# A change to a kernel

A Trainium2 kernel in raw Bass. Each change is traced through the code before it is run; then its result is given, and at the end why.

## The inputs

From the reference program:

~~~python
D_MODEL = 1024
BATCH = 1
SEQ = 256
DEPTH = 2
MIX_WIDTH = D_MODEL
GDN_HEADS = 4
GDN_HEAD_DIM = 128
GDN_WIDTH = GDN_HEADS * GDN_HEAD_DIM
GDN_CONV = 4
GDN_CHUNK = 64
NSA_HEADS = 8
NSA_KV_HEADS = 2
NSA_HEAD_DIM = 64
NSA_WIDTH = NSA_HEADS * NSA_HEAD_DIM
NSA_KV_WIDTH = NSA_KV_HEADS * NSA_HEAD_DIM
CMP_LEN = 32
CMP_STRIDE = 16
CMP_HIDDEN = 2 * NSA_HEAD_DIM
SEL_BLOCK = 64
N_SELECT = 16
WINDOW = 512
Q_BLOCK = 128
ROPE_THETA = 500000.0
ROT_DIM = NSA_HEAD_DIM // 4
D_FF = 2816
N_ADA = 9
NORM_EPS = 1e-6
IN_SIZES = (3 * GDN_WIDTH, GDN_WIDTH, GDN_HEADS, GDN_HEADS,
            NSA_WIDTH, NSA_KV_WIDTH, NSA_KV_WIDTH, NSA_KV_WIDTH,
            NSA_KV_WIDTH, NSA_KV_WIDTH, NSA_KV_WIDTH, 3 * NSA_HEADS)
IN_WIDTH = sum(IN_SIZES)
N_MIXERS = 2
N_META = 16
BLOCK = 128
EPS = 1e-6
NEG_INF = -1e30
FOX_HEADS = 16
FOX_HEAD_DIM = D_MODEL // FOX_HEADS
FOX_IN = 3 * D_MODEL + FOX_HEADS
FOX_FORGET_BIAS = 2.0
HG_HEADS = 8
HG_KEY_DIM = 128
N_GROUPS = 4
TOP_K = 2
def setup_inputs(seed=0):
    out = dict(first_inputs(seed))
    for name, value in second_inputs(seed + 1).items():
        if name != "x":
            out[name + "_2"] = value
    return out
def setup_inputs(seed=0):
    import zlib
    import numpy as np
    out = dict(_drawn_inputs(seed))
    spreads = {}
    factors = {'norm_g': 2.789,
     'gdn_norm_g': 5.031,
     'cmp_pe_k': 4.696,
     'nsa_norm_g': 4.081,
     'fox_norm_2': 3.613,
     'fox_b_f_2': 2.75,
     'fox_q_norm_2': 4.021,
     'fox_k_norm_2': 7.068,
     'hg_norm_2': 3.996,
     'hg_b_f_2': 64.0,
     'hg_lb_logits_2': 2.976,
     'hg_o_norm_2': 14.468,
     'moe_b_grp_2': 23.765,
     'moe_b_rt_2': 16.221,
     'moe_norm_2': 6.003}
    for name, (base, spread) in spreads.items():
        noise = np.random.default_rng([zlib.crc32(name.encode()), seed]).standard_normal(out[name].shape)
        drawn = base * np.exp(spread * noise) if base else spread * noise
        out[name] = jnp.asarray(drawn.astype(out[name].dtype))
    for name, factor in factors.items():
        out[name] = (out[name] * factor).astype(out[name].dtype)
    return out
~~~

## The kernel

This version passes the check below. Parts that the changes do not touch are left out, as marked.

~~~python
import itertools
from contextlib import ExitStack
import numpy as np
import concourse.bass as bass
from concourse import mybir
P = 128
D = 1024
KC = D // P
T1 = 256
META = 16
T2 = T1 + META
DEPTH = 2
# ... lines 13 to 17 left out
W = 64
SLOTS = 2 * T2
# ... lines 20 to 25 left out
RING = 8
# ... lines 27 to 29 left out
KT2 = ((0, META), (META, P), (META + P, P))
# ... lines 31 to 33 left out
HI_RING = 6
# ... lines 35 to 45 left out
CONST, NCONST = layout([("ident", P), ("ones", P), ("invf", 1), ("eps", 1), ("upper", P), ("negrow", T2), ("strict", P),
# ... lines 47 to 55 left out
def stage_list():
    out = [("ada", 0, 0, ADA_FIRST)]
    for l in range(DEPTH):
        out += [("ffn", l, 0), ("mix", l), ("ffn", l, 1)]
    return out + [("final",), ("fox",), ("moe", 0), ("hg",), ("moe", 1)]
# ... lines 61 to 76 left out
    first = MIX_FIRST[l] + sum(MIX_ADA[l][:p])
    return range(first, first + MIX_ADA[l][p]) if p < 6 else ()
def share_slab(l, i, step):
    return 2 + 3 * step + share_past(l, i, step) + (3 if step + 1 < FFN_STEPS else 1)
# ... lines 81 to 86 stand in the diff
        if st[0] == "ada":
            out += [("ada", st[1], s) for s in range(st[2], st[3])]
        elif st[0] == "ffn":
            out += [("gate", st[1], st[2], 0, "pe"), ("up", st[1], st[2], 0, "pe")]
            for s in range(FFN_STEPS):
# ... lines 92 to 95 left out
                out += [("ada", layer, i) for i in range(lo, hi)]
        elif st[0] == "mix":
            for p, i in enumerate(MIX_ORDER):
                out += [("cmpw", st[1], s, "pe") for s in range(2)] if p == 8 else []
                out += [("mixin", st[1], i, "pe")] + [("ada", st[1], n) for n in mix_share(st[1], p)]
# ... lines 101 to 106 left out
        elif st[0] == "moe":
# ... lines 108 to 117 left out
HG_CUT = META + P
# ... lines 119 to 126 left out
def fox_work(n):
    return [(w[0], int(w[1:])) for w in FOX_FILL.get(n, ())]
# ... lines 129 to 138 left out
def releases(plan):
    count = dict(up_done=0, y_done=0, ada_sum=0, proj_done=0, xu=0, xd=0)
    out = []
    for s in plan:
# ... lines 143 to 152 left out
        elif s[0] == "edown":
            name, n = "xd", 1
# ... lines 155 to 161 left out
        elif s[0] == "ada":
# ... lines 163 to 168 left out
def slab_jobs(s):
    return {"mixin": (2, 2, 3, 3, 2, 2, 6, 6, 2, 2, 2, 3, 3, 2), "cmpw": (1, 4), "mixout": (18, 2, 2, 2), "foxout": (10, 2, 2, 2), "hgout": (10, 2, 2, 2),
            "foxin": (2,) * 8 + (3,) * 4,
            "hgin": (2,) * 8 + (3,) * 4 + (2,) * 4}.get(s[0], (2,) * 4)[s[-2]]
def stage_jobs(st):
# ... lines 174 to 195 left out
    elif st[0] == "hg":
        out += [("hq", c, c // 2, c % 2 * P, "act") for c in range(2 * KC)]
        value = lambda t: [("hv", (i, t), 8 + i, 0, "act") for i in range(4)]
        gate = lambda c0: [("hgate", c, 12 + c // 2, c % 2 * P, "act") for c in range(c0, c0 + 4)]
        out += value(0) + value(1) + gate(0) + value(2) + gate(4)
# ... lines 201 to 204 left out
def job_table(stages):
    jobs, read, n = [], [], {"act": 0, "dve": 0}
    for st in stages:
        for j in stage_jobs(st):
            n[j[4]] += 1
            jobs.append(j)
            read.append(("proj_" + j[4], n[j[4]]))
    return jobs, read
def norm_bank(stages, q):
    return 0 if stages[q - 1][0] in ("ada", "ffn") else 7
def x_written(stages):
    out, steps, jobs, dve_jobs, h = [("x_in", 16)], 0, 0, 0, 0
    for st in stages:
        h += KC if st[0] != "ada" else 0
        if st[0] == "ffn":
            steps += FFN_STEPS
            out.append(("y_added", KC * (steps // FFN_STEPS)))
        elif st[0] == "moe":
            out.append(("moe_x", MOE_ADDS * (st[1] + 1)))
        elif st[0] in ("mix", "fox", "hg"):
# ... lines 225 to 235 left out
def slab_array(s, a):
    k = s[0]
    part = lambda w, i, at=0: rows(w[:, at + i * COLS:at + (i + 1) * COLS], KC)
    if k == "ada":
# ... lines 240 to 270 left out
def vec_pack(a):
    two = lambda v: np.concatenate([v, v]).reshape(P, 1)
    conv = a["gdn_conv_w"].reshape(DEPTH * 4 * 12, P)
    parts = {
        "c": cols(a["c"][0], KC), "ada_b": cols(a["ada_b"], DEPTH * NADA), "norm_g": cols(a["norm_g"], DEPTH * 3 * KC),
        "final_g": cols(a["final_norm_g"], KC), "conv": conv.T, "gdn_g": a["gdn_norm_g"].T,
        "nsa_g": np.concatenate([two(a["nsa_norm_g"][l]) for l in range(DEPTH)], axis=1),
        "fox_g": cols(a["fox_norm_2"], KC), "qg": two(a["fox_q_norm_2"][0]), "kg": two(a["fox_k_norm_2"][0]),
# ... lines 279 to 290 left out
def const_pack():
    r = np.arange(P)
    q, k = r[:, None], r[None, :]
    out = {"ident": np.eye(P), "ones": np.ones((P, P)), "upper": q <= k, "strict": k < q, "blk64": q // 64 == k // 64}
# ... lines 295 to 332 left out
class Marks:
# ... lines 334 to 340 left out
    def value(self, engine, key):
        return self.noted[engine][key] if self.noted else 1
def build(nc, ap, stages, marks):
    plan = slab_plan(stages)
    free, arrive = releases(plan), arrivals(plan)
    with ExitStack() as ctx:
        sb = lambda name, shape, dt=F32: ctx.enter_context(nc.sbuf_tensor(name, shape, dt))
# ... lines 348 to 355 left out
        sq = sb("sq", [P, KC, T2])
        hid = sb("hid", [P, 2, 2, T2])
# ... lines 358 to 363 left out
        ps = ctx.enter_context(nc.psum_tensor("ps", [P, 8, 512], F32))
        col = lambda name, i=0, n=1: vec[:, VEC[name][0] + i:VEC[name][0] + i + n]
        cst = lambda name, i=0, n=P: const[:, CONST[name][0] + i:CONST[name][0] + i + n]
        ident, ones, upper = cst("ident"), cst("ones"), cst("upper")
# ... lines 368 to 377 left out
        aside = [v.rearrange("p (k n) -> p k n", k=2) for v in
                 (sq.rearrange("p k n -> p (k n)")[:, 0:SLAB], view(21264, SLAB))]
        s = {n: sem(n) for n in (
            "consts", "tables_in", "x_in", "meta_in", "pos_in", "cond_ready", "cond_rows", "cond_wide", "table_ready", "act_chain", "dve_chain",
            "sq_ready", "ss_ready", "rstd_ready", "h_mul", "h_ready", "ada_sum", "w_hi", "w_lo",
            "h_hi", "h_lo",
            "up_done", "silu_done", "hid_done", "y_done", "y_added", "aside_in", "proj_done", "proj_act",
            "proj_dve", "rope_ready", "out_done", "pe_step", "act_step", "dve_step",
            "xu", "xd", "moe_x",
            *(f"{n}{l}" for l in range(2) for n in ("gb_in", "gb_ps", "gb_ready", "gated", "d_up", "d_silu", "d_hid",
                                                    "d_y", "dense_pe", "dense_act", "dense_dve",
                                                    "sparse_pe", "sparse_act", "sparse_dve")))}
        slot_loaded = [sem(f"slot{i}_loaded") for i in range(RING)]
        def slab_here(eng, i):
            slot, value = arrive[i]
            eng.wait_ge(slot_loaded[slot], value)
# ... lines 394 to 401 left out
        def _(sp):
            sp.dma_start(vec[:, 0:VEC_EARLY], ap["vec"][:, 0:VEC_EARLY]).then_inc(s["consts"], 16)
            sp.dma_start(const[:, 0:CONST_EARLY], ap["const"][:, 0:CONST_EARLY]).then_inc(s["consts"], 16)
            sp.dma_start(x[:, :, META:T2], ap["xT"].rearrange("p (k n) -> p k n", k=KC)).then_inc(s["x_in"], 16)
            def load_tables():
                sp.dma_start(x[:, :, 0:META], ap["metaT"].rearrange("p (k n) -> p k n", k=KC)).then_inc(s["meta_in"], 16)
                sp.dma_start(arena[:, 0:T1].bitcast(I32), ap["pos"]).then_inc(s["pos_in"], 16)
                sp.dma_start(vec[:, VEC_EARLY:], ap["vec"][:, VEC_EARLY:]).then_inc(s["tables_in"], 16)
                sp.dma_start(const[:, CONST_EARLY:], ap["const"][:, CONST_EARLY:]).then_inc(s["tables_in"], 16)
            def load(i):
                if i >= RING:
                    name, value = free[i - RING]
                    sp.wait_ge(s[name], value)
                if paired(plan, i):
                    name, value = free[i + 1 - RING]
                    sp.wait_ge(s[name], value)
                    both = ap["slabs"][i:i + 2].rearrange("n p w -> (n p w)").rearrange("(p w) -> p w", p=P)
                    sp.dma_start(ring[:, i % RING:i % RING + 2, :].rearrange("p n w -> p (n w)"), both)\
# ... lines 420 to 422 left out
                sp.dma_start(ring[:, i % RING, 0:w], ap["slabs"][i, :, 0:w]).then_inc(slot_loaded[i % RING], 16)
            edges = list(itertools.accumulate(len(slab_plan([st])) for st in stages))
            moe_at = {at - 6 * NE + 2 + RING: q for q, (at, st) in enumerate(zip(edges, stages)) if st[0] == "moe"}
            for i in range(len(plan)):
                if i in moe_at:
                    q = moe_at[i]
                    sp.wait_ge(s["ss_ready"], sum(r[0] != "ada" for r in stages[:q + 1]))
                    for hh in range(2):
                        sp.dma_start(aside[hh].rearrange("p k n -> p (k n)"), ap["aside"][2 * stages[q][1] + hh])\
                            .then_inc(s["aside_in"], 16)
                if not (i and paired(plan, i - 1)):
                    load(i)
# ... lines 435 to 443 stand in the diff
            def mark(ins, *key):
                marks.put(name(engine), key)
                ins.then_inc(s[name(engine)], 1)
            def await_(other, *key):
                eng.wait_ge(s[name(other)], marks.value(name(other), key))
            return mark, await_
        jobs, job_read = job_table(stages)
# ... lines 451 to 456 stand in the diff
        blocks = [slice(32 * b, 32 * b + 32) for b in range(4)]
        KCMP, HC, VCMP, CB = SMALL + 264, 11108, 11168, 11296
        VB, KBE, KD, DECT, LL, QE, TT, OT, NW, STATE, VN = (11300, 12324, 13348, 14372, 15396, 16420, 17444, 18468,
                                                           19492, 20004, 20516)
# ... lines 461 to 473 left out
        nsa_out = hid.rearrange("p a b n -> p (a b n)")[:, 0:2 * 4 * P].rearrange("p (i n) -> p i n", i=2)
# ... lines 475 to 477 left out
        def taken(eng, q, *key):
            name, value = job_read[job_at[q] + mix_jobs.index(key)]
            eng.wait_ge(s[name], value)
        before = lambda q, e: sum(j[4] == e for j in jobs[:job_at[q]])
# ... lines 482 to 522 left out
        XE, PM, PRQ, ROWS, HTOK, XS, SILE, HTE, HIDE, YSB, GE, GTMP = (2620, 3644, 5276, 5470, 6560, 9632, 14496, 15008,
# ... lines 524 to 528 left out
        POSQ, SLOT, SLQ, GATE = GBC, RT + 392, RT + 398, RT + 404
# ... lines 530 to 532 left out
        def up_at(e, k, hh):
            return (4 * e if e < 2 else 8 + 6 * (e - 2)) + 2 * k + hh
        def down_at(e, hh):
            return (6 + 6 * e if e + 1 < NE else 6 * NE - 4) + hh
# ... lines 537 to 546 left out
        def split_seq(q, st):
            return [i for i in split_slabs if slab_at[q] <= i < slab_at[q + 1]] if st[0] == "ffn" else []
        def norm_of(st):
            if st[0] == "ffn" or st[0] == "mix":
# ... lines 551 to 553 left out
            name, at = {"final": ("final_g", 0), "fox": ("fox_g", 0), "hg": ("hg_g", 0)}.get(st[0], ("moe_g", None))
# ... lines 555 to 558 left out
        def sum_slab(eng, i):
            _, l, at = plan[i]
            slab_here(eng, i)
            wt = ring[:, i % RING, :].rearrange("p (f k) -> p f k", f=2)
# ... lines 563 to 569 left out
        def _(pe):
            trip = [None]
            def w(name, value, per_trip):
                pe.wait_ge(s[name], value if trip[0] is None else trip[0] * per_trip + value)
# ... lines 574 to 577 left out
            def run_jobs(q, st, lo, hi, slab, job, rhs=h, h_at=None, behind=False):
                n = T1 if st[0] == "mix" else T2
                seen = None
                for i, (kind, idx, sl, c0, _) in list(enumerate(stage_jobs(st)))[lo:hi]:
# ... lines 582 to 592 left out
                    wt = slab_view(nth_slab(st, slab, sl))
                    if kind == "cmp":
                        wt = slab_view(nth_slab(st, slab, sl), 16)
# ... lines 596 to 631 left out
                    elif kind in ("vtok", "gba", "fv", "hv"):
# ... lines 633 to 635 left out
                        if kind == "gba":
                            wt = ring[:, nth_slab(st, slab, sl) % RING, 0:KC * 32].rearrange("p (k n) -> p k n", k=KC)
# ... lines 638 to 652 left out
            def pe_l2(q, l, idx, b):
                if idx % 2 == 0:
                    await_("act", q, "sq", idx // 2)
# ... lines 656 to 920 left out
            def hg_scan(q, st, slab, job):
# ... lines 922 to 1000 left out
                for p in range(2):
                    await_("act", q, "hosq", 1 + p)
                    for c in range(4):
                        mm = nc.tensor.matmul(ps[:, p, c * P:(c + 1) * P], ones, sq[:, 4 * p + c, HG_CUT:T2], start=True,
# ... lines 1005 to 1015 left out
            def keep_clock(b, n):
                for _ in range(n):
                    nc.tensor.matmul(bank(b, T2), ident, h[:, 0, 0:T2], start=True, stop=True)
            def unread(b, n):
                for _ in range(n):
                    nc.tensor.matmul(bank(b, T1), ident, const[:, 0:T1], start=True, stop=True)
            def sort_tokens(q, l):
# ... lines 1023 to 1025 left out
                for u in range(3):
                    un = KT2[u][1]
                    mm = nc.tensor.matmul(ps[:, 7, 0:NE], ones[0:un], m3[0:un, u], start=(u == 0), stop=(u == 2))
                mark(mm, q, "count")
                for t in range(3):
                    for u in range(t + 1):
                        un = KT2[u][1]
                        mm = nc.tensor.matmul(ps[:, 6, NE * t:NE * t + NE], (upper if u == t else ones)[0:un], m3[0:un, u],
# ... lines 1034 to 1039 left out
            def gather(q, half, mark_at, wait_at, banks, ks=range(KC)):
# ... lines 1041 to 1043 left out
                for k in ks:
                    wait_at("dve", q, "lo", 2 + 3 * (k // 4))
                    if k - ks[0] >= 4:
                        wait_at("act", q, "xs", half, k - 4)
                    for t, (at, size) in enumerate(KT2):
                        for w, rows_of in enumerate((hi, lo)):
                            mm = nc.tensor.matmul(bank(banks[(k - ks[0]) % 4], T2), rows_of[0:size, t, k * P:(k + 1) * P],
                                                  pm[0:size, t, half * T2:(half + 1) * T2], start=(t == 0 and w == 0),
                                                  stop=(t == 2 and w == 1))
                    mark_at(mm, q, "xs", half, k)
            def slot_rows(q):
                await_("dve", q, "gates")
                for t, (at, size) in enumerate(KT2):
                    for v, c in enumerate((SLQ, SLQ + 1, GATE, GATE + 1)):
                        value = view(c + 2 * t, 1)[0:size].to_broadcast([size, P])
                        mm = nc.tensor.matmul(ps[:, 4 + v, at:at + size], value, ident[0:size, 0:size],
                                              start=True, stop=True)
                return mm
            def sparse_pe(q, l, slab):
                mark2, await2 = stepper("pe", l)
                xe, hte, hide = view(XE, 2, KC, W), view(HTE, 2, 2 * P), view(HIDE, 2, 2, P)
                ysb, ge = view(YSB, 2, 512), view(GE, 2, T2)
                def up_part(e, k):
                    if k == 0:
                        await2("act", "xe", e)
                        if e >= 2:
                            await2("dve", "hte", e - 2)
                    for hh in range(2):
                        slab_here(pe, slab + up_at(e, k, hh))
                    for c in range(4):
                        for hh in range(2):
                            wt = slab_view(slab + up_at(e, k, hh), 4)
                            mm = nc.tensor.matmul(ps[W * hh:W * hh + W, e % 2, :], xe[:, e % 2, 4 * k + c], wt[:, c],
                                                  start=(k == 0 and c == 0), stop=(k == 1 and c == 3))
                    mm.then_inc(s["xu"], 1)
                def turn(e):
                    await2("dve", "hte", e)
                    if e:
                        await2("dve", "hide", e - 1)
# ... lines 1083 to 1085 left out
                def down_part(e):
                    await2("dve", "hide", e)
                    if e:
                        await2("act", "ysb", e - 1)
                    for hh in range(2):
                        if e:
                            slab_here(pe, slab + down_at(e, hh))
                            wt = slab_view(slab + down_at(e, hh), 2)
                        else:
                            pe.wait_ge(s["aside_in"], 32 * (l + 1))
                            wt = aside[hh]
                        for j in range(2):
                            for dh in range(2):
                                mm = nc.tensor.matmul(ps[W * dh:W * dh + W, 3, :], hide[:, e % 2, j, W * hh:W * hh + W],
                                                      wt[:, j, 512 * dh:512 * dh + 512], start=(hh == 0 and j == 0),
# ... lines 1101 to 1108 stand in the diff
                        n = 8 * e + 2 * i
                        if n >= 4:
                            pe.wait_ge(s["moe_x"], MOE_ADDS * l + 2 * (n - 2))
                        for dh in range(2):
                            rows64 = slice(W * dh, W * dh + W)
                            mm = nc.tensor.matmul(ps[:, 4 + 2 * (i % 2) + dh, 0:T2], ysb[rows64, e % 2, i * P:(i + 1) * P],
                                                  ge[rows64, e % 2], start=True, stop=True)
                        mark2(mm, "add", e, i)
                keep_clock(2, 5)
                up_part(0, 0)
                up_part(0, 1)
                mark2(slot_rows(q), "rows")
                for e in range(NE):
# ... lines 1122 to 1141 stand in the diff
                for k in range(KC):
                    pe.wait_ge(s["h_mul"], h_at + k + 1)
                    mm = nc.tensor.matmul(ps[0:36, 4, 0:T2], wr[:, k], h[:, k, 0:T2], start=(k == 0), stop=(k == KC - 1))
                mark(mm, q, "lgt")
                token_rows(q, 0)
                await_("act", q, "lgt")
                for t, at in enumerate((0, META, META + P)):
# ... lines 1149 to 1153 left out
            def dense_pe(q, l, slab):
                steps = 2 * NE
                mark2, await2 = stepper("pe", l, "dense")
                def up(k):
                    ex, hh = divmod(k, 2)
                    for f in range(2):
# ... lines 1160 to 1162 left out
                        for j, b in ((0, 0), (1, 2)):
                            for kk in range(2):
                                i = slab + up_at(ex, kk, hh)
                                if f == 0 and j == 0:
                                    slab_in(i)
                                wt = slab_view(i, 4)
                                for c in range(4):
                                    at = j * STEP + f * P
                                    mm = nc.tensor.matmul(bank(b + f, T2), wt[:, c, at:at + P], h[:, 4 * kk + c, 0:T2],
                                                          start=(kk == 0 and c == 0), stop=(kk == 1 and c == 3))
                        if hh and f:
# ... lines 1174 to 1176 left out
                def down(k):
                    ex, hh = divmod(k, 2)
                    i = slab + down_at(ex, hh)
                    wt = slab_view(i, 2) if ex else aside[hh]
                    w(f"d_hid{l}", 2 * k + 2, 16)
                    if ex:
# ... lines 1183 to 1195 stand in the diff
                        w(f"gb_ready{l}", e, 4)
                    nc.tensor.matmul(bank(6, T2), ones[0:NE], view(GSEL, 2, T2)[0:NE, e % 2], start=True, stop=True)\
                        .then_inc(s[f"gb_ps{l}"], 1)
                def step(k):
# ... lines 1200 to 1204 left out
                for k in range(4, KC):
                    await_("act", q, "xs", 0, k)
                await2("dve", "gt")
# ... lines 1208 to 1229 left out
                with pe.Else():
                    sparse_pe(q, l, slab)
            summed = [0] * (len(stages) + 1)
            norms_before = [sum(r[0] != "ada" for r in stages[:q]) for q in range(len(stages) + 1)]
# ... lines 1234 to 1242 stand in the diff
            def ss_behind(q, c):
                if c % 2 and c >= 3 and q < len(stages):
                    ss_pair(q, (c - 3) // 2)
# ... lines 1246 to 1255 left out
            def up_split(t, i, n, first=False, h_at=None):
                for f in range(2):
# ... lines 1258 to 1260 left out
                    for j in range(2):
# ... lines 1262 to 1264 left out
                        cols = slice(f * P, (f + 1) * P)
# ... lines 1266 to 1271 left out
            def down_split(q, t, i, n, a):
# ... lines 1273 to 1275 left out
                for d in range(KC):
                    cols = slice(d * P, (d + 1) * P)
# ... lines 1278 to 1286 left out
            for q, st in enumerate(stages):
                slab = slab_at[q]
                if st[0] == "ada":
                    spread_cond()
                    for pair in range(4):
                        ss_pair(q + 1, pair)
                    continue
                n, _, shift = norm_of(st)
                for pair in range(summed[q], 4):
                    ss_pair(q, pair)
# ... lines 1297 to 1300 left out
                if st[0] == "ffn":
# ... lines 1302 to 1376 left out
        def _(act):
            chain = [0]
            trip = [None]
            def w(name, value, per_trip):
                act.wait_ge(s[name], value if trip[0] is None else trip[0] * per_trip + value)
# ... lines 1382 to 1385 left out
            def split_hi(i):
                m = split_at[i]
                slab_here(act, i)
                if m >= HI_RING:
                    name, value = free[split_slabs[m - HI_RING]]
                    act.wait_ge(s[name], value)
# ... lines 1392 to 1412 left out
            def mix_task(q, st, i):
# ... lines 1414 to 1417 left out
                if kind in ("qkv", "z"):
                    act.wait_ge(s["proj_done"], j + 1)
                    dst = view(QI, 12, T1 + 3)[:, idx, 3:] if kind == "qkv" else view(ZS, 4, T1)[:, idx]
                    nc.scalar.copy(dst, bank(b, T1)).then_inc(s["proj_act"], 1)
# ... lines 1422 to 1601 left out
            def hg_act(q, job, st):
# ... lines 1603 to 1629 left out
                for t, (at, n) in enumerate(KT2):
# ... lines 1631 to 1693 left out
                    if t == 1:
                        await_("act", q, "ho", 1)
                        mark(nc.scalar.activation(sq[:, :, 0:HG_CUT], ho[:, :, 0:HG_CUT], ACT.Square), q, "hosq", 0)
                for p in range(2):
                    await_("pe", q, "hon", 1 + p)
                    v = sq[:, 4 * p:4 * p + 4, HG_CUT:T2]
# ... lines 1700 to 1703 left out
            def take_sorted(q, half, mark_at, wait_at, banks, ks=range(KC)):
                xs = view(XS, KC, SLOTS + W)
                for k in ks:
                    wait_at("pe", q, "xs", half, k)
                    if half == 1 and k == 0:
                        await_("dve", q, "xpad")
                    mark_at(nc.scalar.copy(xs[:, k, half * T2:(half + 1) * T2], bank(banks[(k - ks[0]) % 4], T2)), q, "xs", half, k)
            def sparse_act(q, l):
                mark2, await2 = stepper("act", l)
# ... lines 1713 to 1719 left out
                def silu_e(e):
                    act.wait_ge(s["xu"], 2 * NE * l + 2 * e + 2)
                    if e >= 2:
                        await2("dve", "hte", e - 2)
                    mark2(nc.scalar.activation(sile[:, e % 2], ps[:, e % 2, 0:STEP], ACT.Silu), "sile", e)
                def take_y(e):
                    act.wait_ge(s["xd"], 2 * NE * l + 2 * e + 2)
                    if e >= 2:
                        await2("pe", "add", e - 2, 3)
                    mark2(nc.scalar.copy(ysb[:, e % 2], ps[:, 3, :]), "ysb", e)
                await_("act", q, "xs", 0, KC - 1)
# ... lines 1731 to 1733 left out
                for e in range(NE):
                    if 2 <= e and e + 1 < NE:
                        silu_e(e + 1)
                    if e == 2:
                        take_sorted(q, 1, mark2, await2, (4, 5, 6, 7), PIECES[2])
                        await2("act", q, "xs", 1, KC - 1)
                    if e + 2 < NE:
                        gather(e + 2)
                    if e < 2:
                        silu_e(e + 1)
                        take_sorted(q, 1, mark2, await2, (4, 5, 6, 7), PIECES[e])
                    take_y(e)
            def route(q, l):
# ... lines 1747 to 1756 left out
                await_("dve", q, "pair")
                mark(nc.scalar.activation(view(PAIR, 3), view(PAIR, 3), ACT.Exp), q, "pair")
            def dense_act(q, l):
                steps = 2 * NE
                mark2, await2 = stepper("act", l, "dense")
                def gates(e):
                    w(f"gb_ps{l}", e + 1, 4)
                    nc.scalar.copy(view(GBC, 2, T2)[:, e % 2], bank(6, T2)).then_inc(s[f"gb_ready{l}"], 1)
                def step(k):
# ... lines 1766 to 1769 left out
                    for f in range(2):
# ... lines 1771 to 1777 left out
                        nc.scalar.activation(sil[:, f, 0:T2], bank(f, T2), ACT.Silu).then_inc(s[f"d_silu{l}"], 1)
                await2("pe", "gt")
# ... lines 1780 to 1797 left out
                    sparse_act(q, l)
            def norm_root(q, n_norm, n):
                if stages[q][0] == "fox":
                    act.wait_ge(s["meta_in"], 16)
# ... lines 1802 to 1810 stand in the diff
            def shifted(st, n_h, n, shift):
                for k in range(KC):
                    act.wait_ge(s["h_mul"], n_h + k + 1)
                    if st[0] == "ffn":
# ... lines 1815 to 1829 left out
            for q, st in enumerate(stages):
                slab = slab_at[q]
                if st[0] == "ada":
# ... lines 1833 to 1838 left out
                if stages[q - 1][0] != "ada":
                    norm_root(q, n_norm, n)
                first = stages[q - 1][0] == "ada"
# ... lines 1842 to 1850 left out
                if st[0] == "ffn":
# ... lines 1852 to 1866 left out
                elif st[0] == "mix":
# ... lines 1868 to 1870 left out
                    def evict(i):
# ... lines 1872 to 1877 left out
                        nc.scalar.copy(dst, bank((job + i) % 4, T1)).then_inc(s["proj_act"], 1)
# ... lines 1879 to 1940 left out
        def _(dve):
            chain = [0]
            trip = [None]
            def w(name, value, per_trip):
                dve.wait_ge(s[name], value if trip[0] is None else trip[0] * per_trip + value)
# ... lines 1946 to 1977 left out
            def y_out(q, st, job, first, n):
                for c in range(KC):
                    dve.wait_ge(s["proj_done"], job + first + c + 1)
                    n = P if st[0] in ("hg", "mix") else n
                    src, xd = bank((job + first + c) % 4, n), x[:, c, T2 - n:T2]
# ... lines 1983 to 1988 left out
            def gdn_gates(q, l):
                ba, u8, sp, na = view(SMALL, 2, 32), view(SMALL + 184, 2, 4), view(SMALL + 192, 2, 4), view(SMALL + 204, 2, 4)
# ... lines 1991 to 1995 left out
                mark(nc.vector.scalar_tensor_tensor(out=sp, in0=u8, scalar=0.0, in1=na, op0=ALU.max, op1=ALU.add), q, "sp")
                await_("dve", q, "sp")
# ... lines 1998 to 2089 left out
            def y_half(q, st, job, lo, hi):
                for c in range(lo, hi):
                    dve.wait_ge(s["proj_done"], job + 45 + c + 1)
                    xd = x[:, c, T2 - T1:T2]
                    nc.vector.scalar_tensor_tensor(out=xd, in0=bank(4 + c % 2, T1), scalar=gate_col(st[1], 1, c), in1=xd,
                                                   op0=ALU.mult, op1=ALU.add).then_inc(s["proj_dve"], 1)
            def gdn(q, l, job):
# ... lines 2097 to 2174 left out
                for t in range(2):
# ... lines 2176 to 2183 left out
                    for c in {0: range(3), 1: range(3, KC)}[t]:
                        dve.wait_ge(s["proj_done"], job + 53 + c + 1)
                        xd = x[:, c, META:META + P]
                        nc.vector.scalar_tensor_tensor(out=xd, in0=ps[:, (7, 5)[c % 2], 0:P], scalar=gate_col(l, 1, c), in1=xd,
                                                       op0=ALU.mult, op1=ALU.add).then_inc(s["proj_dve"], 1)
            def nsa_rope(q, l):
                nqk, tmp = view(NQK, 7, T1), view(RTMP, 2, T1)
                for b in range(4):
                    m = 2 if b < 3 else 1
                    two = lambda t: t.rearrange("p (a n) -> p a n", a=1).to_broadcast([P, m, T1])
# ... lines 2194 to 2285 left out
            def fox_in(q, job, d):
                i = job + fox_job(d)
                dve.wait_ge(s["proj_done"], i + 1)
                nc.vector.tensor_copy(fox_chunk(d), bank(i % 2, T2)).then_inc(s["proj_dve"], 1)
            def fox_half(q, job, c):
                i = job + 28 + c
                dve.wait_ge(s["proj_done"], i + 1)
                nc.vector.tensor_tensor(x[:, c], bank(i % 2, T2), x[:, c], ALU.add).then_inc(s["proj_dve"], 1)
# ... lines 2294 to 2330 left out
            def hg_dve(q, job):
# ... lines 2332 to 2444 left out
                for p, (cs, ts) in enumerate(((slice(0, 8), slice(0, HG_CUT)), (slice(0, 4), slice(HG_CUT, T2)),
                                              (slice(4, 8), slice(HG_CUT, T2)))):
                    await_("act", q, "hon", p)
                    mark(nc.vector.scalar_tensor_tensor(out=ho[:, cs, ts], in0=ho[:, cs, ts], scalar=col("hg_og"),
                                                        in1=sq[:, cs, ts], op0=ALU.mult, op1=ALU.mult), q, "hon", p)
# ... lines 2450 to 2454 left out
            def low_rows(q, g):
# ... lines 2456 to 2458 left out
                cut = slice(4 * half * P, 4 * (half + 1) * P)
# ... lines 2460 to 2471 left out
            def sort_tokens(q, l):
# ... lines 2473 to 2481 left out
                mark(nc.vector.tensor_tensor_scan(starts, ones[:, 0:NE], cnt, 0.0, ALU.mult, ALU.add), q, "ends")
# ... lines 2483 to 2505 left out
                pair, gate = view(PAIR, 3), view(GATE, 3, 2)
                await_("act", q, "gexp")
                mark(nc.vector.tensor_reduce(view(GSUM, 3), view(GEXP, 3, 4), X_AXIS, ALU.add), q, "gsum")
                await_("act", q, "pair")
                await_("dve", q, "gsum")
                mark(nc.vector.scalar_tensor_tensor(out=view(GDEN, 3), in0=pair, scalar=1.0, in1=view(GSUM, 3),
# ... lines 2512 to 2515 left out
                mark(nc.vector.tensor_tensor(gate[:, :, 1], gate[:, :, 0], pair, ALU.mult), q, "gates")
                place(q, 1)
                mark(nc.vector.memset(view(XS, KC, SLOTS + W)[:, :, SLOTS:], 0.0), q, "xpad")
            def sparse_dve(q, l):
                mark2, await2 = stepper("dve", l)
                sile, hte, hide = view(SILE, 2, 2 * P), view(HTE, 2, 2 * P), view(HIDE, 2, 2 * P)
                ge, tmp, rows4 = view(GE, 2, T2), view(GTMP, 2, T2), view(ROWS, 4, T2)
                def hidden_e(e):
                    await2("act", "sile", e)
                    if e >= 2:
                        await2("pe", "turn", e - 2)
                    mark2(nc.vector.tensor_tensor(hte[:, e % 2], ps[:, e % 2, STEP:2 * STEP], sile[:, e % 2], ALU.mult),
                          "hte", e)
                def take_turn(e):
                    await2("pe", "turn", e)
                    if e >= 2:
                        dve.wait_ge(s["xd"], 2 * NE * l + 2 * (e - 1))
                    mark2(nc.vector.tensor_copy(hide[:, e % 2], ps[:, 2, 0:2 * P]), "hide", e)
                def gate_rows(e):
                    if e:
                        await2("dve", "ge", e - 1)
# ... lines 2537 to 2540 left out
                    if e >= 2:
                        await2("pe", "add", e - 2, 3)
                    await2("dve", "gtmp", e, 1)
                    mark2(nc.vector.tensor_tensor(ge[:, e % 2], tmp[:, 0], tmp[:, 1], ALU.add), "ge", e)
# ... lines 2545 to 2567 stand in the diff
                rev = cst("rev", PER_GROUP - n, n).rearrange("p (a n) -> p a n", a=1).to_broadcast([P, 3, n])
                mark(nc.vector.tensor_reduce(top, values, X_AXIS, ALU.max), q, name + "max")
                await_("dve", q, name + "max")
                mark(nc.vector.tensor_tensor(cand, values, wide(top), ALU.is_equal), q, name + "eq")
# ... lines 2572 to 2577 left out
            def route(q, l):
# ... lines 2579 to 2601 left out
                mark(nc.vector.tensor_tensor(view(PAIR, 3), view(EMAX2, 3), view(EMAX1, 3), ALU.subtract), q, "pair")
# ... lines 2603 to 2611 left out
            def dense_dve(q, l):
# ... lines 2613 to 2619 left out
                def gated(k):
                    par = k % 2
                    w(f"gb_ready{l}", k // 2 + 1, 4)
                    for f in range(2):
                        u = 2 * k + f
                        w(f"d_silu{l}", u + 1, 16)
                        nc.vector.tensor_tensor(hid[:, par, f, 0:T2], bank(2 + f, T2), sil[:, f, 0:T2], ALU.mult)\
                            .then_inc(s[f"gated{l}"], 1)
                        w(f"gated{l}", 2 * k + f + 1, 16)
                        nc.vector.tensor_tensor(hid[:, par, f, 0:T2], hid[:, par, f, 0:T2],
# ... lines 2630 to 2643 stand in the diff
                            select_gates((k + 1) // 2 + 1)
                        gated(k + 1)
                    dense_add(k)
                mark2, await2 = stepper("dve", l, "dense")
# ... lines 2648 to 2651 left out
                await2("dve", "og")
# ... lines 2653 to 2676 left out
            def norm(n_norm, n_h, n, scale, shift, out, last):
                if last is not None:
                    for name, value in last:
                        dve.wait_ge(s[name], value)
# ... lines 2681 to 2685 left out
            def split_lo(i):
                dve.wait_ge(s["w_hi"], split_at[i] + 1)
                wt = slab_view(i)
                nc.vector.tensor_tensor(low_view(i), wt, hi_slab(i).bitcast(F32), ALU.subtract)\
                    .then_inc(s["w_lo"], 1)
            def hidden_split(t, n):
                for f in range(2):
                    u = 2 * t + f
                    v, v_hi = hid[:, t % 2, f, 0:n], hid_hi[:, t % 2, f]
# ... lines 2695 to 2709 left out
            def y_add(t, n, gate):
                for d in range(KC):
                    if d % 2 == 0:
                        dve.wait_ge(s["y_done"], KC * t + d + 2)
                    xd = x[:, d, T2 - n:T2]
                    ins = nc.vector.scalar_tensor_tensor(out=xd, in0=ps[:, 3 + d // 2, d % 2 * T1:d % 2 * T1 + n],
                                                         scalar=gate(d), in1=xd, op0=ALU.mult, op1=ALU.add)
# ... lines 2717 to 2741 left out
            for q, st in enumerate(stages):
                if st[0] == "ada":
# ... lines 2744 to 2747 left out
                if st[0] in ("ffn", "mix"):
# ... lines 2749 to 2872 left out
def kernel(**inputs):
    import concourse.bacc as bacc
    from concourse.bass_utils import run_bass_kernel_spmd
    stages = stage_list()
    arrays = host_arrays({k: np.asarray(v) for k, v in inputs.items()}, stages)
    noted = None
    for _ in range(2):
# ... lines 2880 to 2882 left out
        ap["outT"] = nc.dram_tensor("outT", (P, KC * T1), F32, kind="ExternalOutput").ap()
# ... lines 2884 to 2888 left out
~~~

## The check

Each version is built for the chip and then run in the instruction-level simulator with its race detector on. The run must end, and the outputs must be finite and agree with the reference within bounds. A version can fail by a data race, a semaphore race, a deadlock, NaN or inf, wrong values, a read of memory that it has not written, or a refusal by the build. The simulator fills memory that was never written with NaN and refuses most reads of bytes that still belong to an earlier tile.

## Change 1, to the kernel above

~~~diff
--- before.py
+++ after.py
@@ -81,6 +81,8 @@
 FFN_STEPS = F // STEP
 PIECES = (range(0, 3), range(3, 6), range(6, KC))
 MOE_ADDS = 2 * KC * NE
+MOE_LEFT = (6, 4, 2, 0)
+MOE_ORDER = (0, 4, 1, 5, 2, 6, 3, 7)
 def slab_plan(stages):
     out = []
     for st in stages:
@@ -435,9 +437,12 @@
                 if i == RING + 1:
                     load_tables()
             name, value = x_written(stages)[-1]
-            sp.wait_ge(s[name], value)
-            sp.dma_start(ap["outT"].rearrange("p (k n) -> p k n", k=KC), x[:, :, META:T2]).then_inc(s["out_done"], 16)
-            sp.wait_ge(s["out_done"], 16)
+            for i in range(4):
+                sp.wait_ge(s[name], value - MOE_LEFT[i])
+                two = slice(i, i + 5, 4)
+                sp.dma_start(ap["outT"].rearrange("p (k n) -> p k n", k=KC)[:, two], x[:, two, META:T2])\
+                    .then_inc(s["out_done"], 16)
+            sp.wait_ge(s["out_done"], 64)
         def stepper(engine, l=None, path="sparse"):
             eng = {"pe": nc.tensor, "act": nc.scalar, "dve": nc.vector}[engine]
             name = (lambda e: e + "_step") if l is None else (lambda e: f"{path}_{e}{l}")
@@ -451,6 +456,7 @@
         written = x_written(stages)
         bank = lambda i, n=512: ps[:, i, 0:n]
         xs = lambda n: x[:, :, T2 - n:T2]
+        square_pair = lambda q, i: slice(i, i + 5, 4) if stages[q - 1][0] == "moe" else slice(2 * i, 2 * i + 2)
         QI, QO, ZS, NQK, VC, KC2, VT, SMALL = 0, 3108, 6180, 7204, 8996, 9252, 10276, 10788
         UU, PC, LOW, DDC, UC, TC = 0, 1024, 1536, 2048, 2304, 2560
         low_at = lambda lev: view(LOW + 256 * (lev % 2), 8, 32)
@@ -1101,8 +1107,8 @@
                                                       stop=(hh == 1 and j == 1))
                         mm.then_inc(s["xd"], 1)
                 def combine(e):
-                    if e < 2:
-                        await2("act", q, "xs", 1, PIECES[e + 1][-1])
+                    if e < 3:
+                        await2("act", q, "xs", 1, PIECES[e][-1])
                     await2("act", "ysb", e)
                     await2("dve", "ge", e)
                     for i in range(4):
@@ -1122,20 +1128,18 @@
                     if e + 1 < NE:
                         up_part(e + 1, 0)
                     turn(e)
+                    if e:
+                        combine(e - 1)
                     if e + 1 < NE:
                         up_part(e + 1, 1)
                     if e < 3:
                         if e == 0:
                             await2("dve", "rows")
-                        elif e == 1:
-                            await2("act", q, "xs", 1, PIECES[0][-1])
                         else:
-                            pe.wait_ge(s["moe_x"], MOE_ADDS * l + 2 * KC)
+                            pe.wait_ge(s["moe_x"], MOE_ADDS * l + 2 * KC * e)
                         gather(q, 1, mark2, lambda engine, *key: (await2 if engine == "act" else await_)(engine, *key),
                                (4, 5, 6, 7), PIECES[e])
                     down_part(e)
-                    if e:
-                        combine(e - 1)
                 combine(NE - 1)
             def route(q, l, h_at):
                 wr = col("wr", l * KC * 36, KC * 36).rearrange("p (k n) -> p k n", k=KC)
@@ -1183,13 +1187,13 @@
                         slab_in(i)
                     else:
                         pe.wait_ge(s["aside_in"], 32 * (l + 1))
-                    for d in range(KC):
-                        if KC * k + d >= 2:
-                            w("moe_x", MOE_ADDS * l + KC * k + d - 1, 8 * KC)
+                    for i, d in enumerate(MOE_ORDER):
+                        if KC * k + i >= 2:
+                            w("moe_x", MOE_ADDS * l + KC * k + i - 1, 8 * KC)
                         for f in range(2):
-                            mm = nc.tensor.matmul(bank(4 + d % 2, T2), wt[:, f, d * P:(d + 1) * P], hid[:, hh, f, 0:T2],
+                            mm = nc.tensor.matmul(bank(4 + i % 2, T2), wt[:, f, d * P:(d + 1) * P], hid[:, hh, f, 0:T2],
                                                   start=(f == 0), stop=(f == 1))
-                        mm.then_inc(s[f"d_y{l}" if d < KC - 1 else "xd"], 1)
+                        mm.then_inc(s[f"d_y{l}" if i < KC - 1 else "xd"], 1)
                 def spread_gates(e):
                     w(f"gb_in{l}", e + 1, 4)
                     if e:
@@ -1234,9 +1238,10 @@
             def ss_pair(q, pair):
                 n, nb = norm_of(stages[q])[0], norms_before[q]
                 pe.wait_ge(s["sq_ready"], 4 * nb + pair + 1)
-                for k in (2 * pair, 2 * pair + 1):
-                    mm = nc.tensor.matmul(bank(norm_bank(stages, q), n), ones, sq[:, k, 0:n], start=(k == 0),
-                                          stop=(k == KC - 1))
+                two = sq[:, square_pair(q, pair), 0:n]
+                for k in range(2):
+                    mm = nc.tensor.matmul(bank(norm_bank(stages, q), n), ones, two[:, k], start=(pair == 0 and k == 0),
+                                          stop=(pair == 3 and k == 1))
                 if pair == 3:
                     mm.then_inc(s["ss_ready"], 1)
                 summed[q] = pair + 1
@@ -1802,9 +1807,10 @@
                 name, value = written[q]
                 nc.scalar.preload_act_table_set("natural_log_exp_and_others")
                 for i in range(4):
-                    act.wait_ge(s[name], value if name in ("moe_x", "x_in") else value - 6 + 2 * i)
-                    nc.scalar.activation(sq[:, 2 * i:2 * i + 2, 0:n], x[:, 2 * i:2 * i + 2, T2 - n:T2], ACT.Square)\
-                        .then_inc(s["sq_ready"], 1)
+                    left = {"moe_x": MOE_LEFT[i], "x_in": 0}.get(name, 6 - 2 * i)
+                    act.wait_ge(s[name], value - left)
+                    two = square_pair(q, i)
+                    nc.scalar.activation(sq[:, two, 0:n], x[:, two, T2 - n:T2], ACT.Square).then_inc(s["sq_ready"], 1)
                 act.wait_ge(s["ss_ready"], n_norm + 1)
                 link(nc.scalar.activation(rstd[:, 0:n], bank(norm_bank(stages, q), n), ACT.Ln, scale=1.0 / D, bias=eps))
                 nc.scalar.activation(rstd[:, 0:n], rstd[:, 0:n], ACT.Exp, scale=-0.5).then_inc(s["rstd_ready"], 1)
@@ -2545,23 +2551,21 @@
                 def add(e):
                     for i in range(4):
                         await2("pe", "add", e, i)
-                        for dh in range(2):
-                            d = 4 * dh + i
-                            if e:
-                                dve.wait_ge(s["moe_x"], MOE_ADDS * l + 2 * (8 * (e - 1) + 2 * i + dh + 1))
-                            nc.vector.tensor_tensor(x[:, d], ps[:, 4 + 2 * (i % 2) + dh, 0:T2], x[:, d], ALU.add)\
-                                .then_inc(s["moe_x"], 2)
+                        if e:
+                            dve.wait_ge(s["moe_x"], MOE_ADDS * l + 2 * (8 * (e - 1) + 2 * i + 2))
+                        two, b = x[:, i:i + 5:4], 4 + 2 * (i % 2)
+                        nc.vector.tensor_tensor(two, ps[:, b:b + 2, 0:T2], two, ALU.add).then_inc(s["moe_x"], 4)
                 await2("pe", "rows")
                 mark2(nc.vector.tensor_copy(view(ROWS, 4, T2), ps[:, 4:8, 0:T2]), "rows")
                 await2("dve", "rows")
                 hidden_e(0)
                 for e in range(NE):
                     take_turn(e)
+                    if e:
+                        add(e - 1)
                     gate_rows(e)
                     if e + 1 < NE:
                         hidden_e(e + 1)
-                    if e:
-                        add(e - 1)
                 add(NE - 1)
             def first_of(q, name, values, top, cand, index, onehot, n):
                 wide = lambda v: v.rearrange("p (t a) -> p t a", a=1).to_broadcast([P, 3, n])
@@ -2630,14 +2634,14 @@
                                                 view(GBC, 2, T2)[:, k // 2 % 2], ALU.mult)\
                             .then_inc(s[f"d_hid{l}"], 1)
                 def dense_add(k):
-                    for d in range(KC):
-                        if d < KC - 1:
-                            w(f"d_y{l}", (KC - 1) * k + d + 1, 8 * (KC - 1))
+                    for i, d in enumerate(MOE_ORDER):
+                        if i < KC - 1:
+                            w(f"d_y{l}", (KC - 1) * k + i + 1, 8 * (KC - 1))
                         else:
                             w("xd", 2 * NE * l + k + 1, 8)
                         if k:
-                            w("moe_x", MOE_ADDS * l + KC * (k - 1) + d + 1, 8 * KC)
-                        nc.vector.tensor_tensor(x[:, d], bank(4 + d % 2, T2), x[:, d], ALU.add).then_inc(s["moe_x"], 1)
+                            w("moe_x", MOE_ADDS * l + KC * (k - 1) + i + 1, 8 * KC)
+                        nc.vector.tensor_tensor(x[:, d], bank(4 + i % 2, T2), x[:, d], ALU.add).then_inc(s["moe_x"], 1)
                 def step(k):
                     if k + 1 < steps:
                         if (k + 1) % 2 == 0 and (k + 1) // 2 + 1 < NE:
~~~

### Trace

1. The hunks, in order.
 - Constants: `MOE_LEFT = (6, 4, 2, 0)` and `MOE_ORDER = (0, 4, 1, 5, 2, 6, 3, 7)`.
 - SP tail: four output DMAs of chunks (i, i+4), `out_done` to 64.
 - `square_pair`: chunks (i, i+4) after a moe stage, else (2i, 2i+1).
 - `combine`: `if e < 3`, waiting on `PIECES[e][-1]`.
 - Sparse PE loop: `combine(e - 1)` moves up behind `turn(e)`; gather waits `2 * KC * e`.
 - Dense `down`: position i picks bank 4 + i%2, chunk d from `MOE_ORDER`.
 - `ss_pair`: pairs from `square_pair`.
 - `norm_root`: squares wait `value - left`.
 - Sparse `add`: one two-chunk instruction, `moe_x` by 4, moved before `gate_rows`.
 - `dense_add`: the same order as `down`.

2. Operands of the new add. `x[:, i:i+5:4]` gives chunks i and i+4; for i = 3, 3:8:4 gives 3 and 7, inside KC = 8. Shape [P, 2, 272]. `ps[:, b:b + 2, 0:T2]` is [P, 2, 272] over banks 4,5 or 6,7. `combine` puts half dh in bank `4 + 2 * (i % 2) + dh`, chunk 4dh+i, so the halves match. One PSUM input and fp32: legal by the Trainium skill's PSUM page, which allows VectorE at most one tensor input from PSUM.

3. Count of `moe_x`. Sparse: 4 adds × 4 = 16 per expert; dense: 8 × 2 half-steps = 16 per expert. Both reach 16·NE = `MOE_ADDS`. The self wait for (e, i) is 2(8(e−1)+2i+2) = 4(4(e−1)+i+1), exactly the end of add (e−1, i), which wrote the same chunks.

4. Does `combine` overwrite an unread bank? With a = 4e+i, n = 2a, the wait is 4(a−1): adds 0..a−2 are complete, and a−2 was the last reader of that bank pair. For a = 2 the wait is 4, so add 0 is done; for a = 3 it is 8. Closed by `MOE_ADDS * l + 2 * (n - 2)`.

5. Banks 4 to 7 between gather and combine.
 - Trip 0: gather piece 0 after `await2("dve", "rows")`.
 - Trip 1: `combine(0)` waits for ACT's eviction of piece 0 (chunk 2); gather piece 1 then waits `moe_x` 16, all of add(0).
 - Trip 2: `combine(1)` waits for chunk 5; gather piece 2 waits 32, all of add(1).
 - Trip 3: `combine(2)` waits for chunk 7.
 Each bank's last reader is named. A piece has at most three chunks, so the k−4 wait is never needed within one.

6. Can the reordering deadlock? Trip 1: PE `turn(1)` needs hte 1, made by DVE in trip 0 from sile 1, which needs `xu` 4 from PE's `up_part(1, 1)` in trip 0. `combine(0)` needs ysb 0 and ge 0, both made in trip 0 of ACT and DVE. DVE's `take_turn(1)` needs only `turn(1)`, then `add(0)` frees the gather. In trip 2, `combine(1)` needs ysb 1, which ACT makes after silu 2 and piece 1; PE issued `up_part(2, 1)`, gather 1 and `down_part(1)` in trip 1. Ge 1 follows `add(0)`. ACT's trip 2 begins with silu 3, fed by `up_part(3, 1)` after `combine(1)`. In a middle trip e, `combine(e-1)` needs ysb e−1, whose ACT predecessor silu e needs `up_part(e, 1)` of PE trip e−1. No cycle is visible; part of `turn` and of ACT's inner `gather` is left out.

7. Dense path. Position i writes bank 4+i%2 after `moe_x` KC·k+i−1, meaning position i−2 has been read; `dense_add` reads the same bank with the same d. `d_y` counts positions 0 to 6 and `xd` the last one. Consistent.

8. Output DMAs. In the sparse tail `moe_x` stands at total −12, −8, −4, 0 after adds 0 to 3. The wait total−6 is met at total−4, after add 2; it needs add 0. Total−4 needs add 1; total−2 needs add 2 and total needs add 3, and both are met after add 3. In dense the count after pair i is exactly total−6+2i. All chunks are written before they are read. The only wait on `out_done` is the full 64 of four DMAs.

9. Squares after moe. The same thresholds guard ACT's reads of x. `sq` also holds `aside[0]`, but only expert 0's down matmuls read that, long before the last expert's adds. `ss_pair` uses the same chunk pairs, starts once and stops once.

10. Which bank does that sum write? `norm_bank` returns `0 if stages[q - 1][0] in ("ada", "ffn") else 7`. So hg, the stage behind moe 0, accumulates in bank 7. Formerly its first matmul followed `sq_ready`, which followed the full `moe_x`, hence every add. That was the ordering the old wait carried.

11. Now the sparse last expert: combine (NE−1, 3) writes banks 6 and 7, and add 3 reads `ps[:, 6:8, 0:T2]`. ACT's square for pair 0 waits only total−6, met by add 2 at total−4; pair 1 waits total−4, met at the same moment. Neither follows add 3. `sq_ready` rises, PE passes `pe.wait_ge(s["sq_ready"], 4 * nb + pair + 1)`, and the first matmul, `start=True`, writes bank 7 columns 0:272 on all partitions.

12. Does anything else hold PE? After `combine(NE - 1)` the sparse function ends without a wait for that add. The hg stage reaches `for pair in range(summed[q], 4): ss_pair(q, pair)` straight after `norm_of`. The last combine's own wait covers adds only through (NE−1, 1). No printed line orders add 3's read before the matmul. The PSUM page says to guard by bank × quadrant, and that a TensorE write beside a VectorE read collides even at other columns.

13. Dense and bank 7: in the last steps the down matmuls use banks 4 and 5 and `spread_gates` uses bank 6, so the early squares do no harm there. The branch condition and the routing counts are not printed. With W = 64 slots per expert the sparse branch is the one meant for ordinary routing, but the scaled biases leave some doubt.

14. Weighing. Loop order, counts, gather banks and output slices close. The remaining fault is bank 7: the pair 0 and pair 1 sums of hg's norm against the final sparse add of moe 0. On typical timing add 3 may finish first and the values may come out right, yet the accesses are unordered, which the race detector should report. The forecast is a data race, unless the inputs take the dense branch.

Verdict before the run: it fails with a data race (chance of passing: 21 in 100).

### Result

The version failed with a data race.

~~~text
PsumBankConflict: PSUM bank conflict (core 0): PE WRITE(ps) and the earlier DVE READ(ps) both use PSUM bank 7, partitions 0-31, and nothing orders them: the earlier instruction is DVE instruction #2253 and engine PE is only synchronized with DVE instructions through #2252.
Prior Instruction I-30017 : DVE TensorTensor out=[dt.float32@x_set+816:[[2176, 128], [1088, 2], [1, 272]]] in=[dt.float32@ps_set+3072:[[4096, 128], [512, 2], [1, 272]], dt.float32@x_set+816:[[2176, 128], [1088, 2], [1, 272]]] op=AluOpType.add  update:S[moe_x]+=4
Current Instruction I-15413 :  PE Matmult wait:S[sq_ready]>=37 out=[dt.float32@ps_set+3584:[[4096, 128], [1, 272]]] in=[dt.float32@sq_set:[[2176, 128], [1, 272]], dt.float32@constants_set+128:[[2008, 128], [1, 128]]] start_tensor_calc=True stop_tensor_calc=False tile_size=(128, 128) tile_position=(0, 0) 
~~~

## Trying a fix

Steps 11 and 12: the PE write waiting `sq_ready` 37 is pair 0's sum, and DVE #2253, unordered, is the final sparse add, reading `ps_set+3072` (banks 6 and 7). A wait for all of `moe_x` before `ss_pair` opens bank 7 supplies the order; the early squares stay.

~~~diff
--- before.py
+++ after.py
@@ -1238,4 +1238,6 @@
             def ss_pair(q, pair):
                 n, nb = norm_of(stages[q])[0], norms_before[q]
+                if pair == 0 and stages[q - 1][0] == "moe":
+                    pe.wait_ge(s["moe_x"], MOE_ADDS * (stages[q - 1][1] + 1))
                 pe.wait_ge(s["sq_ready"], 4 * nb + pair + 1)
                 two = sq[:, square_pair(q, pair), 0:n]
~~~

The last add carries `moe_x` to `MOE_ADDS * (l + 1)` on both branches, so PE touches bank 7 only after its read. That add needs only matmuls issued earlier, so no cycle arises. The new wait restores on PE the order that the full wait before the squares gave. What remains is a second fault behind the first, in the early squares of ACT, the later stages or the split output DMAs; steps 8 and 9 close these. Chance of passing: 88 in 100.

The patched version passed the check.

The passing run bears out the forecast and shows no second fault behind the first. It was not run on a chip. The wait cures the fault; the sums of pairs 0 and 1 give up their overlap with the last add, while their squares stay early. On the dense branch the wait orders more than bank 7 needs. Another place is `norm_bank`, with a bank whose last access is already ordered before the sum. Steps 8 and 9 cover the squares and output DMAs, not "the later stages".

## Why change 1 failed

The rule is in the Trainium skill's PSUM page: two engines' accesses to one bank × quadrant must be ordered, whatever the columns. Before the change, `value if name in ("moe_x", "x_in")` made every square behind a moe stage wait for the full count. The norm's matmuls inherited from those squares their order behind the adds.

On a chip an overlap raises `PSUM_COLLISION` and mostly corrupts the read (not run).

The trace in hindsight. The forecast of a data race was right. Steps 10 to 12 decided it and hold. Step 13 left open whether the sparse branch runs; the two-chunk add with `update:S[moe_x]+=4` settles that its instructions ran. The contents of `turn` and ACT's inner `gather`, left out in step 6, still rest on unseen lines, though the patched version ran to its end. Step 14 named pair 1 as well; its matmul comes after pair 0 on PE, so the one wait in the patched version covers it too.

To carry over. When a consumer's wait is lowered from a full count to a partial one, list what else the full count ordered, including which PSUM bank the next accumulation writes while the remaining instructions still read it.
